# A change to a kernel

A Trainium2 kernel in raw Bass. Each change is traced through the code before it is run; then its result is given, and at the end why.

## The inputs

From the reference program:

~~~python
D_MODEL = 1024
BATCH = 1
SEQ = 128
DEPTH = 2
DEC_BATCH = 1
DEC_SEQ = 512
PAST_LEN = 128
GRID_W = 64
D_HYENA = 512
HYENA_ORDER = 2
HYENA_POS_BANDS = 16
HYENA_POS_DIM = 1 + 2 * HYENA_POS_BANDS
HYENA_FILTER_HIDDEN = 64
HYENA_WINDOW_SHIFT = 0.05
N_HEADS = 8
N_KV_HEADS = 2
HEAD_DIM = 64
ATT_Q = N_HEADS * HEAD_DIM
ATT_KV = N_KV_HEADS * HEAD_DIM
Q_BLOCK = 128
ROPE_THETA = 10000.0
D_SCONV = 512
N_BRANCH = 3
N_EXPERTS = 16
EXPERT_FF = 512
CAPACITY_FACTOR = 2
NORM_EPS = 1e-6
HY_COLS = (HYENA_ORDER + 1) * D_HYENA
ATT_COLS = ATT_Q + 2 * ATT_KV
SC_COLS = 3 * D_SCONV
GATE_COLS = N_BRANCH * D_MODEL
D_IN = HY_COLS + ATT_COLS + SC_COLS + GATE_COLS
F32 = jnp.float32
kernel_name = 'hybrid_diffusion_hyena_gqa_shortconv_ecmoe_step'
~~~

The reference program's inputs, by name, type and shape:

~~~text
x_prompt: float32 [1, 128, 1024]
x_sample: float32 [1, 512, 1024]
cache_k: float32 [1, 2, 128, 2, 64]
cache_v: float32 [1, 2, 128, 2, 64]
c: float32 [1, 1024]
c_ctx: float32 [1024]
mod_w: float32 [2, 1024, 6144]
mod_b: float32 [2, 6144]
norm1_w: float32 [2, 1024]
norm2_w: float32 [2, 1024]
w_in: float32 [2, 1024, 6912]
hy_short_w: float32 [2, 3, 1536]
hy_short_b: float32 [2, 1536]
hy_w1: float32 [2, 33, 64]
hy_b1: float32 [2, 64]
hy_w2: float32 [2, 64, 64]
hy_b2: float32 [2, 64]
hy_w3: float32 [2, 64, 2048]
hy_b3: float32 [2, 2048]
hy_decay: float32 [2, 2048]
hy_bias: float32 [2, 2, 512]
q_norm_w: float32 [2, 64]
k_norm_w: float32 [2, 64]
sc_w: float32 [2, 3, 512]
sc_b: float32 [2, 512]
w_br_a: float32 [2, 512, 1024]
w_br_b: float32 [2, 512, 1024]
w_br_c: float32 [2, 512, 1024]
w_o: float32 [2, 1024, 1024]
router_w: float32 [2, 1024, 16]
exp_w_gate: float32 [2, 16, 1024, 512]
exp_w_up: float32 [2, 16, 1024, 512]
exp_w_down: float32 [2, 16, 512, 1024]
~~~

## The kernel

This version passes the check below. Parts that the changes do not touch are left out, as marked.

~~~python
from contextlib import ExitStack
import concourse.bass as bass
import numpy as np
from concourse import mybir
ACT = mybir.ActivationFunctionType
ALU = mybir.AluOpType
AX = mybir.AxisListType
F32 = mybir.dt.float32
F32R = mybir.dt.float32r
P = 128
D = 1024
KC = D // P
DEPTH = 2
LI, LS = 128, 512
T = LI + LS
NT = T // P
GROUPS = ((0, 0, LI), (1, LI, T))
HALVES = ((0, T // 2), (T // 2, T))
FRONT, BACK, BACK_R = 56 * 256, 85 * 256 + 128, 50 * 256
DH = 512
NE = 16
EPS = 1e-6
SHIFT = 0.05
HD = 64
NQ, NKV = 8, 2
QK = (NQ + NKV) * HD
QKV = QK + NKV * HD
PAST = 128
POS = 33
FH = 64
CAP = (2 * LI // NE, 2 * LS // NE)
SLOTS = CAP[0] + CAP[1]
ITEM = 2048
SLOT = 4
N_MOD, N_FILT, N_HY, N_SC, N_QKV, N_GATE, N_BR, N_WO, N_EXP = 24, 3, 6, 6, 3, 12, 6, 4, 96
P_MOD = 1
P_DFT = P_MOD + N_MOD
# ... lines 38 to 41 left out
P_BR = P_GATE + N_GATE
P_WO = P_BR + N_BR
P_EXP = P_WO + N_WO
ITEMS = P_EXP + N_EXP
# ... lines 46 to 55 left out
def build(nc, a):
    with ExitStack() as ctx:
        def sb(name, shape):
            return ctx.enter_context(nc.sbuf_tensor(name, shape, F32))
        def sem(name):
            return ctx.enter_context(nc.semaphore(name))
        ring = sb("ring", [P, SLOT, ITEM])
        X = sb("X", [P, KC, T])
        ident = sb("ident", [P, P])
# ... lines 65 to 71 left out
        csi = sb("csi", [P, 2, P])
        cfi = sb("cfi", [P, 2, P])
# ... lines 74 to 77 left out
        cs = sb("cs", [P, KC, 32])
# ... lines 79 to 95 left out
        back = sb("back", [P, BACK])
        ps = ctx.enter_context(nc.psum_tensor("ps", [P, 8, 512], F32))
        def region(kb, shape, parts=P, r=False):
            n = int(np.prod(shape))
            o = int(kb * 256)
            if o < FRONT:
                mem, size = (front_r if r else front), FRONT
            else:
                mem, size, o = (back_r if r else back), (BACK_R if r else BACK), o - FRONT
            assert o + n <= size, (kb, shape)
            v = mem[0:parts, o:o + n]
            names = "abcd"[:len(shape)]
            if len(shape) == 1:
                return v
            return v.rearrange(f"p ({' '.join(names)}) -> p {' '.join(names)}",
                               **{names[i]: shape[i] for i in range(len(shape) - 1)})
        def region_r(kb, shape):
            return region(kb, shape, r=True)
        W2 = region_r(40, [2, 2, 1024])
        zfeat = region(88, [T], POS)
        w3 = region(91, [2048], FH + 1)
# ... lines 117 to 127 stand in the diff
        u_tm, x1_tm = region(86, [NT, DH]), region(96, [NT, DH])
        qkv = region(106, [NT, QKV])
        raw, cv = region(121, [2, T + 3]), region(126.25, [2, T + 1])
        ubuf, rstd = region(131.5, [2, T]), region(131.5, [T])
        sgb = region(136.5, [2, T])
        prep, prep2 = region(121, [2, QK]), region(126.25, [2, QK])
        qT, kT, qj = region(0, [4, T]), region(10, [P + PAST + LS]), region(13, [T])
# ... lines 135 to 144 stand in the diff
        sgin, mtmp = region(106, [4, T]), region(116, [2, T])
        h, sq2, rstd2 = region(0, [KC, T]), region(56, [KC, T]), region(131.5, [T])
        h2_hi, h2_lo = region_r(20, [NT, D]), region_r(56, [NT, D])
        Ps, Pi = region_r(40, [4, NE * HD]), region_r(76, [NE, 32])
        PTs, PTc = region_r(78, [8, LS]), region_r(94, [4, P])
        xs = region(96, [KC, NE, SLOTS])
# ... lines 151 to 160 left out
        landed = [sem(f"item_landed{s}") for s in range(SLOT)]
        item_used = sem("item_used")
        phase = sem("phase")
        cond_in, consts = sem("cond_in"), sem("consts")
        waited = sem("waited")
        lay_net, lay = sem("network_loaded"), sem("layer_vectors")
        s_cs, s_csz = sem("silu_cond"), sem("cs_zeroed")
        modrow_sb, modcol_ready, modcol_read = sem("modrow_sb"), sem("modcol_ready"), sem("modcol_read")
        f_mm, f_arg, f_sin, f_win, f_winread = sem("f_mm"), sem("f_arg"), sem("f_sin"), sem("f_win"), sem("f_winread")
# ... lines 170 to 176 stand in the diff
        OP_Y, OP_M, OP_T = KC, KC + 12, KC + 12 + KC
        OP, OP_HI = OP_T, OP_T + 2 * NT
        o_hi, o_lo = sem("outputs_hi"), sem("outputs_lo")
        w_hi, w_lo = sem("weights_hi"), sem("weights_lo")
        chunk_ready = sem("chunk_ready")
        act_freed, dve_freed = sem("act_freed"), sem("dve_freed")
        conv_done, tr_ready, tr_evac, pads = sem("conv_done"), sem("tr_ready"), sem("tr_evac"), sem("pads_zeroed")
        prep_done = sem("prep_done")
        qs_ready, qrt = sem("q_squares"), sem("q_root")
        sg_ready, sg_free = sem("sg_ready"), sem("sg_free")
        sg_stored = [sem(f"sg_stored{i}") for i in range(2)]
        cache_st = sem("cache_stored")
        a_tr, a_trev, a_ctx = sem("a_tr"), sem("a_tr_evac"), sem("ctx_loaded")
        a_qj, a_s, a_max, a_exp, a_norm, a_pt, a_ptev, a_pv, a_pvev = (sem(n) for n in (
# ... lines 191 to 196 stand in the diff
            "r_lg", "r_sub", "r_exp", "r_aff", "r_affT", "r_aft", "r_mask", "r_maskT", "r_mt", "r_pos", "r_P"))
        t_ready, t_evac, g_ready, g_evac, g_zero = (sem(n) for n in (
            "t_ready", "t_evac", "g_ready", "g_evac", "yc_zeroed"))
        e_x, e_up, e_silu, e_hid, e_t, e_hidT, e_yev, e_ycev = (sem(n) for n in (
            "e_x", "e_up", "e_silu", "e_hid", "e_t", "e_hidT", "e_yev", "e_ycev"))
        e_hlo, e_whi, e_wlo, e_used = sem("e_hidT_lo"), sem("e_weights_hi"), sem("e_weights_lo"), sem("e_quarter_used")
        c_ready, c_read = sem("c_ready"), sem("c_read")
        out_st = sem("out_stored")
        block = ctx.enter_context(nc.Block())
        def apart(eng):
            eng.sem_inc(waited, 1)
        def end_phase(eng, l, n):
            eng.drain().then_inc(phase, 1)
            eng.wait_ge(phase, l * (4 * PHASES) + 4 * (n + 1))
            apart(eng)
        def tok(b):
            return ps[:, 2 * b:2 * b + 2, :].rearrange("p a n -> p (a n)")[:, 384:1024]
# ... lines 214 to 217 left out
        def half_item(u):
# ... lines 219 to 222 left out
            kc = 4 if P_BR <= p < P_WO else KC
# ... lines 224 to 230 left out
        def wait_half_used(eng, l, u):
            if u < UNITS1:
                eng.wait_ge(chunk_ready, l * CHUNKS + half_chunk(u))
            elif u < UNITS1 + 2 * N_BR:
                eng.wait_ge(mg_ready, l * MG + 2 * (u - UNITS1) + 2)
            else:
                eng.wait_ge(mg_ready, l * MG + 24 + u - UNITS1 - 2 * N_BR + 1)
# ... lines 238 to 244 left out
        def freed_by(c):
            def kind(x):
                return "act" if x < 12 or (x - 12) % 6 < 2 or x >= 24 else "dve"
# ... lines 248 to 253 stand in the diff
                eng.wait_ge(act_freed, l * A_FREED + n)
            else:
                eng.wait_ge(dve_freed, l * 8 + n)
# ... lines 257 to 265 left out
        def wait_chunk(eng, l, c):
# ... lines 267 to 269 left out
        def _(sp):
            for s in range(SLOT):
                sp.dma_start(ring[:, s, :], a["stream"][s]).then_inc(landed[s], 16)
            with sp.Fori(1, LAPS * DEPTH) as lap:
                for s in range(SLOT):
                    sp.wait_ge(item_used, lap * SLOT + (s + 1 - SLOT))
                    sp.dma_start(ring[:, s, :], a["stream"][lap * SLOT + s]).then_inc(landed[s], 16)
        @block.gpsimd
        def _(pool):
            pairs = [(tneg, "tneg"), (cfi, "cfi"), (X, "x"), (onesm, "onesm"), (ident, "ident"), (rope, "rope"),
                     (csi, "csi"), (ones1, "ones1"), (utri, "utri"), (iota, "iota")]
            for dst, name in pairs:
# ... lines 282 to 294 stand in the diff
                with pool.Fori(0, 12) as g:
                    for i in range(2):
# ... lines 297 to 307 left out
                apart(pool)
                end_phase(pool, l, 1)
# ... lines 310 to 321 stand in the diff
                    if n >= 4:
                        pool.wait_ge(mg_read, l * MG + n - 3)
                        apart(pool)
                    pool.dma_start(sgin[:, n % 4, :], a["gates"][8 * br + 4 * half + m]).then_inc(sg_in[n % 4], 16)
                for i in range(4, PHASES):
                    if i == 7:
                        pool.memset(yc, 0.0).then_inc(g_zero, 1)
                        with pool.Fori(0, NE // 4) as b:
                            for ee in range(4):
                                pool.wait_ge(item_used, l * ITEMS + b * 24 + (P_EXP + 6 * ee - 8))
# ... lines 332 to 338 left out
        def _(pe):
            def item(l, p, j=0):
                pe.wait_ge(landed[p % SLOT], l * (16 * LAPS) + j * 16 + 16 * (p // SLOT + 1))
                return ring[:, p % SLOT, :]
# ... lines 343 to 353 left out
            def half_ready(l, u):
                pe.wait_ge(w_lo, l * UNITS + u + 1)
                if u % 2:
                    pe.sem_inc(item_used, 1)
            def mean_square(l, src, n):
                for k in range(KC):
                    pe.wait_ge(s_sq, l * 16 + 8 * n + k + 1)
                    for c0, c1 in HALVES:
                        mm = pe.matmul(tokh(0)[:, c0:c1], onesm[:], src[:, k, c0:c1], start=k == 0, stop=k == KC - 1)
                mm.then_inc(s_ms, 1)
            for _ in range(4):
                pe.drain().then_inc(e_used, 1)
            pe.wait_ge(cond_in, 32)
# ... lines 367 to 373 stand in the diff
                        pe.wait_ge(modcol_read, l * N_MOD + 4 * it + s + 3)
                        for c in range(2):
                            mm = pe.matmul(ps[:, 2 + s % 2, 2 * c:2 * c + 2], mrow[:, s, P * c:P * c + P], sel[:],
# ... lines 377 to 389 left out
                def network(n):
                    apart(pe)
                    w, src = ((fw[0:POS, 0:FH], zfeat), (fw[:, FH:2 * FH], fh1))[n]
# ... lines 393 to 412 left out
                for t in range(NT):
                    taps(2 * t)
                    taps(2 * t + 1)
                    if t < 4:
# ... lines 417 to 435 stand in the diff
                def h_part(part, k):
                    return (h_hi, h_lo)[part][:, k, :]
                def transposes(c):
                    pe.wait_ge(conv_done, l * 12 + c + 1)
# ... lines 440 to 448 stand in the diff
                    if c >= 3:
                        wait_chunk_freed(pe, l, c - 3)
# ... lines 451 to 543 left out
                with pe.Fori(1, 3) as j:
                    heads(j, False, False)
                heads(3, False, True)
                for kt in range(NT):
                    values(3, 1, kt)
# ... lines 549 to 592 stand in the diff
                    if n % 2 == 0:
                        half_ready(l, UNITS1 + n // 2)
                    if n >= 4:
# ... lines 596 to 643 left out
                for n in range(3 * KC):
# ... lines 645 to 647 left out
                    bank = ps[:, n % 4, :]
# ... lines 649 to 728 left out
                for m in range(KC):
# ... lines 730 to 732 left out
                    tb = tok(m % 4)
# ... lines 734 to 745 left out
        def _(act):
            def copy(o, i):
                return act.activation(o, i, ACT.Copy)
            def split(l, u):
                p, src = half_item(u)
# ... lines 751 to 753 left out
            def split_first(l, u):
                p, src = half_item(u)
                act.wait_ge(landed[p % SLOT], l * (16 * LAPS) + 16 * (p // SLOT + 1))
                copy(half_dst(u, 0), src).then_inc(w_hi, 1)
            def norm(l, n, squares, root, dst):
# ... lines 759 to 765 left out
                for k in range(KC):
                    act.wait_ge(s_xn, l * 16 + 8 * n + k + 1)
                    for g, c0, c1 in GROUPS:
                        x = dst[:, k, c0:c1] if n else h_x[:, k, c0:c1]
                        ins = act.activation(dst[:, k, c0:c1], x, ACT.Identity, bias=mod[:, 24 * n + k, g:g + 1])
                    ins.then_inc(s_h if n else x_hi, 1)
# ... lines 772 to 775 left out
            act.activation(cs[:, :, 0:2], cond[:], ACT.Silu).then_inc(s_cs, 1)
# ... lines 777 to 779 left out
            act.drain().then_inc(e_ycev, 1)
            for _ in range(2):
# ... lines 782 to 788 stand in the diff
                                 (rw[:], a["router"][l]), (qkw[:], a["qkw"][l])):
                    act.dma_start(dst, src).then_inc(lay, 16)
                act.wait_ge(landed[0], l * (16 * LAPS) + 16)
                copy(w3, ring[0:FH + 1, 0, :]).then_inc(item_used, 1)
                def modulation(it):
                    for s in range(4):
                        act.wait_ge(item_used, l * ITEMS + P_MOD + 4 * it + s + 1)
                        act.wait_ge(modcol_read, l * N_MOD + 4 * it + s + 1)
                        copy(mrow[:, s, :], ps[:, s % 2, 0:256]).then_inc(modrow_sb, 1)
                def sine(n, dst):
                    act.wait_ge(f_arg, l * 2 + n + 1)
                    act.activation(dst[0:FH, :], farg, ACT.Sin).then_inc(f_sin, 1)
# ... lines 801 to 806 left out
                for t in range(NT):
                    if t:
                        act.wait_ge(f_tapsread, l * 10 + 2 * t)
# ... lines 810 to 823 stand in the diff
                def evac_tr(c):
                    act.wait_ge(tr_ready, l * 8 + c + 1)
                    dst = (u_tm, x1_tm)[c // 4][:, :, P * (c % 4):P * (c % 4) + P]
                    src = ps[:, 6:8, :].rearrange("p a n -> p (a n)")[:, 0:T].rearrange("p (t n) -> p t n", t=NT)
                    copy(dst, src).then_inc(tr_evac, 1)
# ... lines 829 to 859 left out
                def turn(it, last):
                    for n in range(8):
# ... lines 862 to 864 left out
                        p, src = half_item(32 + n)
# ... lines 866 to 878 left out
                def exp(j, u):
# ... lines 880 to 882 left out
                    src = ps[:, 2 * (u % 2):2 * (u % 2) + 2, :].rearrange("p a n -> p (a n)")[:, 0:n]
# ... lines 884 to 911 left out
                with act.Fori(1, 3) as j:
                    heads(j, False, False)
# ... lines 914 to 919 stand in the diff
                    copy(m_hi[c // 4][:, c % 4, :], merged[:, c, :]).then_inc(x_hi, 1)
                for br in range(3):
                    if br < 2:
                        split_first(l, UNITS1 + br)
                    for k in range(4):
                        copy(Y_hi[:, br, k, :], Y3[:, br, k, :]).then_inc(x_hi, 1)
# ... lines 926 to 952 left out
                with act.Fori(0, NE // 4) as b:
                    for ee in range(4):
# ... lines 955 to 963 left out
                        def quarter_hi(v):
                            p, src = quarter_item(ee, v)
# ... lines 966 to 988 left out
        def _(dve):
            settle = dve.drain
            def split(l, u):
                src = half_item(u)[1]
                dve.wait_ge(w_hi, l * UNITS + u + 1)
                dve.tensor_tensor(half_dst(u, 1), src, half_dst(u, 0).bitcast(F32), ALU.subtract).then_inc(w_lo, 1)
            def norm(l, n, root, dst):
                def lo(k):
                    dve.wait_ge(x_hi, l * OP_HI + k + 1)
                    for g, c0, c1 in GROUPS:
                        ins = dve.scalar_tensor_tensor(out=h_lo[:, k, c0:c1], in0=h_x[:, k, c0:c1],
# ... lines 1000 to 1006 left out
                for k in range(KC):
                    for g, c0, c1 in GROUPS:
                        ins = dve.scalar_tensor_tensor(out=dst[:, k, c0:c1], in0=X[:, k, c0:c1],
# ... lines 1010 to 1016 left out
            def residual(src, k, gate):
                for g, c0, c1 in GROUPS:
                    ins = dve.scalar_tensor_tensor(out=X[:, k, c0:c1], in0=src[:, c0:c1],
                                                   scalar=mod[:, gate + k, g:g + 1], in1=X[:, k, c0:c1],
                                                   op0=ALU.mult, op1=ALU.add)
                return ins
            dve.memset(cs[:], 0.0)
            dve.memset(eps[:], EPS)
            settle().then_inc(s_csz, 1)
# ... lines 1026 to 1032 stand in the diff
                dve.tensor_scalar(win, dec, -1.0, None, ALU.mult)
                settle()
                dve.tensor_tensor(dec, dec, win, ALU.max).then_inc(f_dec, 1)
                def modulation(it):
                    for s in range(4):
                        dve.wait_ge(modcol_ready, l * N_MOD + 4 * it + s + 1)
                        n = 8 * it + 2 * s
                        dve.tensor_tensor(mod[:, n:n + 2, :],
                                          ps[:, 2 + s % 2, 0:4].rearrange("p (c g) -> p c g", c=2),
                                          vec[:, n:n + 2].unsqueeze(2).to_broadcast([P, 2, 2]),
                                          ALU.add).then_inc(modcol_read, 1)
# ... lines 1044 to 1056 left out
                def taps(n):
# ... lines 1058 to 1070 left out
                    ins = dve.tensor_tensor(fb[:, t, o, :], fdir[:, 1, :], fdir[:, 0, :], ALU.subtract)
                    if t <= 1:
                        settle()
                        ins = dve.tensor_tensor(fa[0:1, t, o, :], fa[0:1, t, o, :], fbias[:, o, :], ALU.add)
                    ins.then_inc(f_tapsread, 1)
# ... lines 1076 to 1080 left out
                for t in range(NT):
                    taps(2 * t)
# ... lines 1083 to 1088 stand in the diff
                                             in1=vec[:, V_N1 + 8 * n:V_N1 + 8 * n + 8].unsqueeze(2)
                                             .to_broadcast([P, KC, 2]),
                                             op0=ALU.add, op1=ALU.mult)
                end_phase(dve, l, 0)
                dve.wait_ge(consts, N_CONSTS)
                for b in range(2):
                    for c0 in (0, LI + 1, T + 2):
                        ins = dve.memset(raw[:, b, c0:c0 + 1], 0.0)
                ins.then_inc(pads, 1)
# ... lines 1098 to 1100 left out
                def conv(dst, src, w, bias):
                    dve.tensor_scalar(dst, src(1), vec[:, w + 1:w + 2], vec[:, bias:bias + 1], ALU.mult, ALU.add)
                    for tap in (0, 2):
                        settle()
                        ins = dve.scalar_tensor_tensor(out=dst, in0=src(tap), scalar=vec[:, w + tap:w + tap + 1],
                                                       in1=dst, op0=ALU.mult, op1=ALU.add)
                    return ins
                for c in range(24):
# ... lines 1109 to 1111 left out
                    if c < 12:
# ... lines 1113 to 1116 left out
                        ins = conv(cv[:, b, :], lambda i: raw[:, b, i:i + T + 1], V_HYW + 3 * c, V_HYB + c)
# ... lines 1118 to 1130 left out
                    if (c - 12) % 6 < 4:
                        dve.wait_ge(act_freed, l * A_FREED + freed_by(12 + 6 * ((c - 12) // 6) + b)[1])
                        for c0, c1, x in pieces:
                            ins = dve.tensor_tensor(raw[:, b, 1 + c0 + x:1 + c1 + x], tokh(c % 3)[:, c0:c1],
# ... lines 1135 to 1138 left out
                    else:
                        for c0, c1, x in pieces:
                            ins = dve.tensor_tensor(Y3[:, 2, j, c0:c1], tokh(c % 3)[:, c0:c1],
# ... lines 1142 to 1146 left out
                for t in range(NT):
# ... lines 1148 to 1150 left out
                    ins = dve.tensor_reduce(st5[:, t, :], prep[:, t % 2, :].rearrange("p (h d) -> p h d", h=10), AX.X,
# ... lines 1152 to 1195 left out
                def row_max(j, u):
# ... lines 1197 to 1199 left out
                    src = ps[:, 2 * (u % 2):2 * (u % 2) + 2, :].rearrange("p a n -> p (a n)")[:, 0:n]
# ... lines 1201 to 1226 left out
                with dve.Fori(0, 3) as j:
                    heads(j, False)
                heads(3, True)
                end_phase(dve, l, 2)
# ... lines 1231 to 1254 stand in the diff
                        dve.wait_ge(x_hi, l * OP_HI + OP_Y + 4 * br + k + 1)
                        dve.tensor_tensor(Y_lo[:, br, k, :], Y3[:, br, k, :], Y_hi[:, br, k, :].bitcast(F32),
                                          ALU.subtract).then_inc(x_lo, 1)
                def merged_lo(c):
                    dve.wait_ge(x_hi, l * OP_HI + OP_M + c + 1)
                    dve.tensor_tensor(m_lo[:, c, :], merged[:, c, :], m_hi[c // 4][:, c % 4, :].bitcast(F32),
                                      ALU.subtract).then_inc(x_lo, 1)
# ... lines 1262 to 1264 left out
                for n in range(24):
# ... lines 1266 to 1269 left out
                    dst = mtmp[:, n % 2, :] if br else merged[:, c, :]
                    ins = dve.tensor_tensor(dst, tokh(n % 4), sgin[:, n % 4, :], ALU.mult)
                    if br:
                        settle()
                        ins = dve.tensor_tensor(merged[:, c, :], merged[:, c, :], dst, ALU.add)
# ... lines 1275 to 1299 left out
                def token_lo(n):
                    dve.wait_ge(x_hi, l * OP_HI + OP_T + n + 1)
                    cols = slice(512 * (n % 2), 512 * (n % 2) + 512)
# ... lines 1303 to 1337 left out
                for n in range(3 * KC):
# ... lines 1339 to 1343 left out
                    else:
                        ins = dve.tensor_copy(xs[:, k, :, CAP[1]:SLOTS],
# ... lines 1346 to 1350 left out
                with dve.Fori(0, NE // 4) as b:
                    for ee in range(4):
                        p0 = P_EXP + 6 * ee
                        def hidden(hf):
                            dve.wait_ge(e_silu, l * 2 * NE + b * 8 + (2 * ee + hf + 1))
                            dve.wait_ge(item_used, l * ITEMS + b * 24 + (p0 + 2 * hf + 2))
                            cols = slice(256 * hf, 256 * hf + 256)
# ... lines 1358 to 1385 left out
                def outputs_lo(m):
                    cols = slice(P * m, P * m + P)
# ... lines 1388 to 1392 left out
                for m in range(KC):
# ... lines 1394 to 1396 left out
                    residual(tok(m % 4), m, 40).then_inc(c_read, 1)
                end_phase(dve, l, 8)
CONSTS = ("ident", "onesm", "ones1", "utri", "sel", "zfeat", "tneg", "rope", "iota", "csi", "cfi", "cs")
def constants():
    f = np.float32
    out = {"ident": np.eye(P), "onesm": np.full((P, P), 1 / D), "ones1": np.ones((P, P)),
           "utri": np.triu(np.ones((P, P)), 1), "iota": np.tile(np.arange(1, HD + 1), (P, 1))}
    sel = np.zeros((P, 2))
    for g in range(2):
# ... lines 1406 to 1418 stand in the diff
    ar, ac = (n // 64)[:, None] * inv, (n % 64)[:, None] * inv
    cosv = np.concatenate([np.cos(ar), np.cos(ar), np.cos(ac), np.cos(ac)], 1)
    sinv = np.concatenate([-np.sin(ar), np.sin(ar), -np.sin(ac), np.sin(ac)], 1)
    out["rope"] = np.stack([x.reshape(4, P, HD).transpose(1, 0, 2) for x in (cosv, sinv)], 1)
    def tables(L):
        k = np.arange(L) + 0.5
        th, ph = np.pi * np.outer(k, k) / L, np.pi * np.outer(np.arange(L), k) / L
# ... lines 1426 to 1433 stand in the diff
    def columns(dst, m, width, kc):
        for i in range(m.shape[1] // width):
            dst[i] = m[:, i * width:(i + 1) * width].reshape(kc, P, width).transpose(1, 0, 2).reshape(P, -1)
    heads = np.concatenate([np.concatenate([np.arange(HD) + HD * j, np.arange(HD) + HD * (4 + j)])
                            for j in range(4)])
    for l in range(DEPTH):
# ... lines 1440 to 1464 left out
def kernel(**inputs):
# ... lines 1466 to 1495 left out
    args = {k: nc.dram_tensor(f"in_{k}", v.shape, F32, kind="ExternalInput").ap() for k, v in arrays.items()}
    args["kspec"] = nc.dram_tensor("kspec", [2, NT, 2, P, DH], F32, kind="Internal").ap()
    args["gates"] = nc.dram_tensor("gates", [24, P, T], F32, kind="Internal").ap()
    for name, shape in (("y", [P, KC, T]), ("new_k", [DEPTH, SEQ_C, P]), ("new_v", [DEPTH, SEQ_C, P])):
        args[name] = nc.dram_tensor(f"out_{name}", shape, F32, kind="ExternalOutput").ap()
# ... lines 1501 to 1505 left out
~~~

## The check

Each version is built for the chip and then run in the instruction-level simulator with its race detector on. The run must end, and the outputs must be finite and agree with the reference within bounds. A version can fail by a data race, a semaphore race, a deadlock, NaN or inf, wrong values, a read of memory that it has not written, or a refusal by the build. The simulator fills memory that was never written with NaN and refuses most reads of bytes that still belong to an earlier tile.

## Change 1, to the kernel above

~~~diff
--- before.py
+++ after.py
@@ -117,11 +117,12 @@
         fa, fb = region(0, [NT, 2, DH]), region(20, [NT, 2, DH])
         win, dec = region(40, [2048]), region(48, [2048])
         fdir = region(56, [2, DH])
-        kout = region(60, [4, DH])
+        kout = region(60, [2, 2, DH])
+        kodd = region(81, [2, DH])
         farg, frnd = region(68, [T], FH), region(70.5, [T], FH)
         fh1, fh2 = region(73, [T], FH), region(75.5, [T], FH + 1)
         fbias = region(78, [2, DH], 1)
-        mrow = region(82, [4, 256])
+        mrow = region(85, [4, 256])
         h_hi, h_lo, h_x = region_r(0, [KC, T]), region_r(20, [KC, T]), region(20, [KC, T])
         Y3 = region(56, [3, 4, T])
         sq = region(56, [KC, T])
@@ -135,10 +136,11 @@
         ctxv = region(15.5, [P])
         PT, PTi = region(16, [2, NT, LS]), region(36, [2, P])
         Pb = region(37, [2, T])
-        Kb = region(0, [NT, 2, DH])
-        Yb = region(20, [NT, 2, DH])
-        CS = region(40, [2, 4, DH])
-        ytmp = region(106, [4, DH])
+        Kp, Kb = region(0, [2, DH]), region(4, [2, 2, 2, DH])
+        Yp, Yb = region(20, [2, DH]), region(24, [2, 2, 2, DH])
+        CSF, CSB = region(40, [2, 4, 256]), region(48, [2, 2, DH])
+        yodd = region(106, [2, 2, DH])
+        ysum, ymul = region(114, [2, 2, DH]), region(122, [4, 2, DH])
         Y_hi, Y_lo = region_r(0, [3, 4, T]), region_r(56, [3, 4, T])
         merged, m_lo = region(86, [KC, T]), region_r(86, [KC, T])
         m_hi = [region_r(30, [4, T]), region_r(0, [4, T])]
@@ -170,7 +172,8 @@
         f_ones, f_dec = sem("f_ones"), sem("f_dec")
         f_taps, f_tapsread = sem("f_taps"), sem("f_taps_read")
         k_ready, k_evac = sem("k_ready"), sem("k_evac")
-        k_stored = [sem(f"k_stored{i}") for i in range(4)]
+        k_odd, k_first = sem("k_odd_copied"), sem("k_prompt_evac")
+        k_stored = [sem(f"k_stored{i}") for i in range(2)]
         s_sq, s_ms, s_rt, s_rstd, s_xn, s_h = (sem(n) for n in (
             "squares", "mean_square", "root", "rstd_ready", "x_normed", "h_ready"))
         x_hi, x_lo = sem("operand_hi"), sem("operand_lo")
@@ -191,6 +194,7 @@
             "a_qj", "a_scores", "a_max", "a_exp", "a_norm", "a_pt", "a_ptev", "a_pv", "a_pvev"))
         cs_loaded, k_loaded, k_free = sem("cs_loaded"), sem("k_loaded"), sem("k_free")
         y_fwd, y_mul, y_inv, y_out = sem("y_fwd"), sem("y_mul"), sem("y_inv"), sem("y_out")
+        y_odd, y_sum = sem("y_odd_copied"), sem("y_summed")
         sg_in = [sem(f"sg_in{i}") for i in range(4)]
         mg_ready, mg_read, MG = sem("merge_ready"), sem("merge_read"), 24 + KC
         r_lg, r_sub, r_exp, r_aff, r_affT, r_aft, r_mask, r_maskT, r_mt, r_pos, r_P = (sem(n) for n in (
@@ -248,6 +252,11 @@
             me = kind(c)
             return me, sum(kind(x) == me for x in range(c + 1))
         A_FREED = 12 + 4 + 9
+        def wait_spectrum(eng, l, n):
+            if n % 5:
+                eng.wait_ge(k_evac, l * 8 + n - n // 5)
+            else:
+                eng.wait_ge(k_first, l * 2 + n // 5 + 1)
         def wait_chunk_freed(eng, l, c):
             who, n = freed_by(c)
             if who == "act":
@@ -282,13 +291,14 @@
                 pool.dma_start(dst[:], a[name]).then_inc(consts, 16)
             for i in range(2):
                 pool.drain().then_inc(sg_free, 1)
-            with pool.Fori(0, DEPTH) as l:
-                for n in range(20):
-                    pool.wait_ge(k_evac, l * 20 + n + 1)
+            for l in range(DEPTH):
+                for n in range(10):
+                    o, u = n // 5, n % 5
+                    wait_spectrum(pool, l, n)
                     apart(pool)
-                    pool.dma_start(a["kspec"][n // 10, (n % 10) // 2, n % 2],
-                                   kout[:, n % 4, :]).then_inc(k_stored[n % 4], 16)
-                for i in range(4):
+                    dst = a["kspec"][o, 1 + 2 * ((u - 1) // 2):3 + 2 * ((u - 1) // 2), (u - 1) % 2] if u else a["kspec"][o, 0]
+                    pool.dma_start(dst.rearrange("i p n -> p i n"), kout[:, n % 2]).then_inc(k_stored[n % 2], 16)
+                for i in range(2):
                     pool.wait_ge(k_stored[i], l * 80 + 80)
                     apart(pool)
                 end_phase(pool, l, 0)
@@ -310,12 +320,13 @@
                 pool.dma_start(kT[:, P:P + PAST], a["ctx_k"][l]).then_inc(a_ctx, 16)
                 pool.dma_start(ctxv, a["ctx_v"][l]).then_inc(a_ctx, 16)
                 end_phase(pool, l, 2)
-                pool.dma_start(CS, a["cs"]).then_inc(cs_loaded, 16)
+                pool.dma_start(region(40, [4096]), a["cs"]).then_inc(cs_loaded, 16)
                 for o in range(2):
                     if o:
-                        pool.wait_ge(y_mul, l * 10 + 5)
+                        pool.wait_ge(y_mul, l * 6 + 3)
                         apart(pool)
-                    pool.dma_start(Kb, a["kspec"][o].rearrange("c r p n -> p c r n")).then_inc(k_loaded, 16)
+                    pool.dma_start(region(0, [NT, 2, DH]),
+                                   a["kspec"][o].rearrange("c r p n -> p c r n")).then_inc(k_loaded, 16)
                 end_phase(pool, l, 3)
                 for n in range(24):
                     half, br, m = n // 12, n % 12 // 4, n % 4
@@ -367,7 +378,7 @@
             pe.wait_ge(s_cs, 1)
             for _ in range(2):
                 pe.drain().then_inc(a_pv, 1)
-            with pe.Fori(0, DEPTH) as l:
+            for l in range(DEPTH):
                 def modulation(it):
                     def turn(s):
                         pe.wait_ge(modrow_sb, l * N_MOD + 4 * it + s + 5)
@@ -417,19 +428,23 @@
                         modulation(2 + t)
                 pe.wait_ge(modrow_sb, l * N_MOD + N_MOD + 4)
                 pe.wait_ge(consts, N_CONSTS)
-                cf = [item(l, P_DFT + r).rearrange("p (t k) -> p t k", t=4) for r in range(2)]
+                cf = [item(l, P_DFT + r)[:, 0:1024].rearrange("p (t k) -> p t k", t=4) for r in range(2)]
                 pe.wait_ge(f_tapsread, l * 10 + 10)
-                for n in range(20):
-                    o, kc, r = n // 10, n % 10 // 2, n % 2
-                    src = (fa, fb)[r]
+                for n in range(10):
+                    o, u = n // 5, n % 5
+                    b = 2 * (n % 2)
                     if n >= 2:
-                        pe.wait_ge(k_evac, l * 20 + n - 1)
-                    if kc == 0:
-                        mm = pe.matmul(ps[:, n % 2, :], cfi[:, r, :], src[:, 0, o, :], start=True, stop=True)
-                    for t in range(4 if kc else 0):
-                        mm = pe.matmul(ps[:, n % 2, :], cf[r][:, t, P * (kc - 1):P * kc], src[:, 1 + t, o, :],
-                                       start=t == 0, stop=t == 3)
-                    mm.then_inc(item_used if n >= 18 else k_ready, 1)
+                        wait_spectrum(pe, l, n - 2)
+                    if u == 0:
+                        for r in range(2):
+                            mm = pe.matmul(ps[:, b + r, :], cfi[:, r, :], (fa, fb)[r][:, 0, o, :], start=True, stop=True)
+                    else:
+                        kt, r = (u - 1) // 2, (u - 1) % 2
+                        for odd in (1, 0):
+                            for t in range(2):
+                                mm = pe.matmul(ps[:, b + odd, :], cf[r][:, 2 * odd + t, P * kt:P * kt + P],
+                                               (fa, fb)[r][:, 1 + 2 * odd + t, o, :], start=t == 0, stop=t == 1)
+                    mm.then_inc(item_used if n >= 8 else k_ready, 1)
                 end_phase(pe, l, 0)
                 mean_square(l, sq, 0)
                 pe.wait_ge(s_rt, l * 2 + 1)
@@ -440,9 +455,9 @@
                     if c:
                         pe.wait_ge(tr_evac, l * 8 + c)
                     for t in range(NT):
-                        x0 = P * t + (t > 0)
-                        mm = pe.transpose(ps[:, 6 + t // 4, P * (t % 4):P * (t % 4) + P], cv[:, c % 2, x0:x0 + P],
-                                          ident[:])
+                        x0 = LI + 1 + 256 * ((t - 1) % 2) + (t - 1) // 2
+                        cols = slice(x0, x0 + 255, 2) if t else slice(0, P)
+                        mm = pe.transpose(ps[:, 6 + t // 4, P * (t % 4):P * (t % 4) + P], cv[:, c % 2, cols], ident[:])
                     mm.then_inc(tr_ready, 1)
                 for c in range(24):
                     half_ready(l, c)
@@ -549,44 +564,52 @@
                 end_phase(pe, l, 2)
                 pe.wait_ge(cs_loaded, l * 16 + 16)
                 for o in range(2):
-                    if o:
-                        pe.wait_ge(y_out, l * 9 + 5)
-                    for kc in range(NT):
-                        n = 5 * o + kc
-                        if kc >= 4:
-                            pe.wait_ge(y_mul, l * 10 + n - 3)
+                    def forward(kt):
+                        for odd in range(2):
+                            if o and kt == 0:
+                                pe.wait_ge(y_out, l * 5 + 2 + 3 * odd)
+                            for r in range(2):
+                                for t in range(2):
+                                    mm = pe.matmul(ps[:, 4 * kt + 2 * odd + r, :], CSF[:, r, 2 * odd + t, P * kt:P * kt + P],
+                                                   u_tm[:, 1 + 2 * odd + t, :], start=t == 0, stop=t == 1)
+                        mm.then_inc(y_fwd, 1)
+                    def inverse(kt, tiles):
+                        pe.wait_ge(y_mul, l * 6 + 3 * o + kt + 1)
+                        for m in tiles:
+                            for odd in range(2):
+                                if not o and odd != m // 2:
+                                    continue
+                                for r in range(2):
+                                    first, last = kt + r == 0, kt + r == 2
+                                    if o == 0:
+                                        mm = pe.matmul(ps[:, m, :], CSB[:, kt, r, P * m:P * m + P], Yb[:, kt, odd, r, :],
+                                                       start=first, stop=last)
+                                    else:
+                                        mm = pe.matmul(ps[:, m, 256 * odd:256 * odd + 256],
+                                                       Yb[:, kt, odd, r, P * m:P * m + P],
+                                                       CSB[:, kt, r, 256 * odd:256 * odd + 256],
+                                                       start=first and odd == 0, stop=last and odd == 1)
+                            if kt:
+                                mm.then_inc(y_inv, 1)
+                    forward(0)
+                    forward(1)
+                    pe.wait_ge(y_sum, l * 4 + 2 * o + 2)
+                    for r in range(2):
+                        mm = pe.matmul(ps[:, 4 + r, :], csi[:, r, :], u_tm[:, 0, :], start=True, stop=True)
+                    mm.then_inc(y_fwd, 1)
+                    inverse(0, range(4))
+                    inverse(1, range(2))
+                    pe.wait_ge(y_mul, l * 6 + 3 * o + 3)
+                    if o == 0:
                         for r in range(2):
-                            bank = 2 * (kc % 4) + r
-                            if kc == 0:
-                                mm = pe.matmul(ps[:, bank, :], csi[:, r, :], u_tm[:, 0, :], start=True, stop=True)
-                            for t in range(4 if kc else 0):
-                                mm = pe.matmul(ps[:, bank, :], CS[:, r, t, P * (kc - 1):P * kc], u_tm[:, 1 + t, :],
-                                               start=t == 0, stop=t == 3)
-                        mm.then_inc(y_fwd, 1)
-                    pe.wait_ge(y_mul, l * 10 + 5 * o + 5)
-                    for m in range(NT - o):
-                        n = 5 * o + m
-                        if m >= 2:
-                            pe.wait_ge(y_out, l * 9 + n - 1)
-                        b = 2 * (m % 2)
-                        if o == 0 and m == 0:
+                            mm = pe.matmul(ps[:, 6, :], csi[:, r, :], Yp[:, r, :], start=r == 0, stop=r == 1)
+                    else:
+                        for m in range(4):
                             for r in range(2):
-                                mm = pe.matmul(ps[:, b, :], csi[:, r, :], Yb[:, 0, r, :], start=r == 0, stop=r == 1)
-                        elif o == 0:
-                            for kc in range(4):
-                                for r in range(2):
-                                    mm = pe.matmul(ps[:, b, :], CS[:, r, kc, P * (m - 1):P * m], Yb[:, 1 + kc, r, :],
-                                                   start=kc + r == 0, stop=kc + r == 4)
-                        else:
-                            tb = tok(m % 2)
-                            for r in range(2):
-                                pe.matmul(tb[:, 0:LI], Yb[:, 0, r, P * m:P * m + P], csi[:, r, :], start=r == 0,
-                                          stop=r == 1)
-                            for kc in range(4):
-                                for r in range(2):
-                                    mm = pe.matmul(tb[:, LI:T], Yb[:, 1 + kc, r, P * m:P * m + P], CS[:, r, kc, :],
-                                                   start=kc + r == 0, stop=kc + r == 4)
-                        mm.then_inc(y_inv, 1)
+                                mm = pe.matmul(ps[:, 6, P * m:P * m + P], Yp[:, r, P * m:P * m + P], csi[:, r, :],
+                                               start=r == 0, stop=r == 1)
+                    mm.then_inc(y_inv, 1)
+                    inverse(1, range(2, 4))
                 end_phase(pe, l, 3)
                 for n in range(24):
                     half, br, m = n // 12, n % 12 // 4, n % 4
@@ -782,7 +805,7 @@
                 act.drain().then_inc(a_exp, 1)
             act.drain().then_inc(a_ptev, 1)
             act.drain().then_inc(a_pvev, 1)
-            with act.Fori(0, DEPTH) as l:
+            for l in range(DEPTH):
                 for dst, src in ((fw[:], a["fw"][l]), (zfeat, a["zfeat"])):
                     act.dma_start(dst, src).then_inc(lay_net, 16)
                 for dst, src in ((vec[:], a["vec"][l]), (dec, a["decay"][l]), (fbias, a["fbias"][l]),
@@ -810,14 +833,20 @@
                     act.activation(win, dec, ACT.Exp, scale=tneg[:, t:t + 1]).then_inc(f_win, 1)
                     if t < 4:
                         modulation(2 + t)
-                for n in range(20):
-                    if n >= 18:
-                        act.wait_ge(item_used, l * ITEMS + P_DFT + n - 17)
+                for n in range(10):
+                    if n >= 8:
+                        act.wait_ge(item_used, l * ITEMS + P_DFT + n - 7)
                     else:
-                        act.wait_ge(k_ready, l * 18 + n + 1)
-                    if n >= 4:
-                        act.wait_ge(k_stored[n % 4], l * 80 + 16 * (n // 4))
-                    copy(kout[:, n % 4, :], ps[:, n % 2, :]).then_inc(k_evac, 1)
+                        act.wait_ge(k_ready, l * 8 + n + 1)
+                    b = 2 * (n % 2)
+                    if n % 5:
+                        if n >= 2:
+                            wait_spectrum(act, l, n - 2)
+                        copy(kodd[:, n % 2, :], ps[:, b + 1, :]).then_inc(k_odd, 1)
+                    else:
+                        if n >= 2:
+                            act.wait_ge(k_stored[n % 2], l * 80 + 16 * (n // 2))
+                        copy(kout[:, n % 2], ps[:, b:b + 2, :]).then_inc(k_first, 1)
                 end_phase(act, l, 0)
                 norm(l, 0, sq, rstd, h_hi)
                 act.wait_ge(pads, l + 1)
@@ -914,6 +943,12 @@
                 heads(3, False, True)
                 evac_values(3)
                 end_phase(act, l, 2)
+                for n in range(4):
+                    o, kt = n // 2, n % 2
+                    act.wait_ge(y_fwd, l * 6 + 3 * o + kt + 1)
+                    if o:
+                        act.wait_ge(y_sum, l * 4 + n - 1)
+                    copy(yodd[:, kt], ps[:, 4 * kt + 2:4 * kt + 4, :]).then_inc(y_odd, 1)
                 end_phase(act, l, 3)
                 def merged_hi(c):
                     act.wait_ge(mg_read, l * MG + (21 + c - 4 if c >= 4 else 9 + c))
@@ -1026,7 +1061,7 @@
             for _ in range(SLOT):
                 settle().then_inc(modcol_read, 1)
             settle().then_inc(e_yev, 1)
-            with dve.Fori(0, DEPTH) as l:
+            for l in range(DEPTH):
                 dve.wait_ge(lay_net, l * 32 + 32)
                 dve.wait_ge(lay, l * 80 + 80)
                 dve.memset(fh2[FH:FH + 1, :], 1.0).then_inc(f_ones, 1)
@@ -1083,6 +1118,21 @@
                     taps(2 * t + 1)
                     if t < 4:
                         modulation(2 + t)
+                settle()
+                for n in range(10):
+                    if n % 5 == 0:
+                        continue
+                    r = (n % 5 - 1) % 2
+                    dve.wait_ge(k_odd, l * 8 + n - n // 5)
+                    if n >= 2:
+                        dve.wait_ge(k_stored[n % 2], l * 80 + 16 * (n // 2))
+                    even, odd = ps[:, 2 * (n % 2), :], kodd[:, n % 2, :]
+                    dve.tensor_tensor(kout[:, n % 2, 0, :], even, odd, ALU.add)
+                    if r == 0:
+                        ins = dve.tensor_tensor(kout[:, n % 2, 1, :], even, odd, ALU.subtract)
+                    else:
+                        ins = dve.tensor_tensor(kout[:, n % 2, 1, :], odd, even, ALU.subtract)
+                    ins.then_inc(k_evac, 1)
                 settle()
                 for n in range(2):
                     dve.scalar_tensor_tensor(out=ws[:, n], in0=mod[:, 24 * n + 8:24 * n + 16, :], scalar=1.0,
@@ -1231,24 +1281,43 @@
                 for o in range(2):
                     dve.wait_ge(k_loaded, l * 32 + 16 * o + 16)
                     apart(dve)
-                    for kc in range(NT):
+                    for kt in range(2):
                         settle()
-                        dve.wait_ge(y_fwd, l * 10 + 5 * o + kc + 1)
-                        uc, us = ps[:, 2 * (kc % 4), :], ps[:, 2 * (kc % 4) + 1, :]
-                        kr, ki = Kb[:, kc, 0, :], Kb[:, kc, 1, :]
-                        for i, (x, y) in enumerate(((uc, kr), (us, ki), (us, kr), (uc, ki))):
-                            dve.tensor_tensor(ytmp[:, i, :], x, y, ALU.mult)
+                        dve.wait_ge(y_odd, l * 4 + 2 * o + kt + 1)
+                        even = ps[:, 4 * kt:4 * kt + 2, :]
+                        dve.tensor_tensor(ysum[:, 0], even, yodd[:, kt], ALU.add)
+                        dve.tensor_tensor(ysum[:, 1], even, yodd[:, kt], ALU.subtract).then_inc(y_sum, 1)
                         settle()
-                        dve.tensor_tensor(Yb[:, kc, 0, :], ytmp[:, 0, :], ytmp[:, 1, :], ALU.add)
-                        dve.tensor_tensor(Yb[:, kc, 1, :], ytmp[:, 2, :], ytmp[:, 3, :],
-                                          ALU.subtract).then_inc(y_mul, 1)
-                    for m in range(NT - o):
-                        dve.wait_ge(y_inv, l * 9 + 5 * o + m + 1)
+                        for i in range(2):
+                            for j in range(2):
+                                dve.tensor_tensor(ymul[:, 2 * i + j], ysum[:, i],
+                                                  Kb[:, kt, i, j].unsqueeze(1).to_broadcast([P, 2, DH]), ALU.mult)
+                        settle()
+                        dve.tensor_tensor(ysum[:, 0, 0], ymul[:, 0, 0], ymul[:, 1, 1], ALU.add)
+                        dve.tensor_tensor(ysum[:, 0, 1], ymul[:, 0, 1], ymul[:, 1, 0], ALU.subtract)
+                        dve.tensor_tensor(ysum[:, 1, 0], ymul[:, 2, 0], ymul[:, 3, 1], ALU.subtract)
+                        dve.tensor_tensor(ysum[:, 1, 1], ymul[:, 2, 1], ymul[:, 3, 0], ALU.add)
+                        settle()
+                        dve.tensor_tensor(Yb[:, kt, 0], ysum[:, 0], ysum[:, 1], ALU.add)
+                        dve.tensor_tensor(Yb[:, kt, 1], ysum[:, 0], ysum[:, 1], ALU.subtract).then_inc(y_mul, 1)
+                    settle()
+                    dve.wait_ge(y_fwd, l * 6 + 3 * o + 3)
+                    for i in range(2):
+                        dve.tensor_tensor(ymul[:, i], ps[:, 4:6, :], Kp[:, i].unsqueeze(1).to_broadcast([P, 2, DH]), ALU.mult)
+                    settle()
+                    dve.tensor_tensor(Yp[:, 0], ymul[:, 0, 0], ymul[:, 1, 1], ALU.add)
+                    dve.tensor_tensor(Yp[:, 1], ymul[:, 0, 1], ymul[:, 1, 0], ALU.subtract).then_inc(y_mul, 1)
+                    for n, m in enumerate((0, 1, None, 2, 3)):
+                        dve.wait_ge(y_inv, l * 10 + 5 * o + n + 1)
                         if o == 0:
-                            ins = dve.tensor_tensor(u_tm[:, m, :], ps[:, 2 * (m % 2), :], x1_tm[:, m, :], ALU.mult)
+                            t, bank = (0, 6) if m is None else (1 + m, m)
+                            dve.tensor_tensor(u_tm[:, t, :], ps[:, bank, :], x1_tm[:, t, :], ALU.mult).then_inc(y_out, 1)
+                        elif m is None:
+                            gate = Y3[:, 0, :, 0:LI]
+                            dve.tensor_tensor(gate, ps[:, 6, :].rearrange("p (m i) -> p m i", m=4), gate, ALU.mult)
                         else:
-                            ins = dve.tensor_tensor(Y3[:, 0, m, :], tok(m % 2), Y3[:, 0, m, :], ALU.mult)
-                        ins.then_inc(y_out, 1)
+                            gate = Y3[:, 0, m, LI:T].rearrange("p (i q) -> p q i", q=2)
+                            dve.tensor_tensor(gate, ps[:, m, :].rearrange("p (q i) -> p q i", q=2), gate, ALU.mult)
                 end_phase(dve, l, 3)
                 def branch_lo(br):
                     for k in range(4):
@@ -1406,13 +1475,14 @@
         sel[g::32, g] = 1
     out["sel"] = sel
     z, tn = np.zeros((POS, T)), np.zeros((P, NT))
+    halves = np.concatenate([np.arange(0, LS, 2), np.arange(1, LS, 2)])
     for (g, c0, c1), L in zip(GROUPS, (LI, LS)):
-        n = np.arange(L)
+        n = halves if g else np.arange(L)
         bands = np.linspace(1e-4, 15, 16)
         ang = 2 * np.pi * n[:, None] * bands[None] / L
         z[:, c0:c1] = np.concatenate([(n / (L - 1))[:, None], np.cos(ang), np.sin(ang)], 1).T
         for t in range(c0 // P, c1 // P):
-            tn[:, t] = -(np.arange(P) + P * t - c0) / (L - 1)
+            tn[:, t] = -n[P * t - c0:P * t - c0 + P] / (L - 1)
     out["zfeat"], out["tneg"] = z, tn
     n = np.arange(LS)
     inv = 10000.0 ** (-np.arange(0, 32, 2) / 32)
@@ -1426,8 +1496,12 @@
         return np.stack([np.cos(th), np.sin(th)]), np.stack([np.cos(ph), np.sin(ph)]) / L
     (ci, fi), (cl, fl) = tables(LI), tables(LS)
     out["csi"], out["cfi"] = ci.transpose(1, 0, 2), fi.transpose(1, 0, 2)
-    out["cs"] = cl.reshape(2, 4, P, LS).transpose(2, 0, 1, 3)
-    out["cf"] = fl.reshape(2, 4, P, LS).transpose(0, 2, 1, 3).reshape(2, P, ITEM)
+    cl, fl = cl[:, halves, 0:256], fl[:, halves, 0:256]
+    forward = cl.reshape(2, 4, P, 256).transpose(2, 0, 1, 3).reshape(P, -1)
+    back = cl.reshape(2, LS, 2, P).transpose(3, 2, 0, 1).reshape(P, -1)
+    out["cs"] = np.concatenate([forward, back], 1)
+    out["cf"] = np.zeros((2, P, ITEM))
+    out["cf"][:, :, 0:1024] = fl.reshape(2, 4, P, 256).transpose(0, 2, 1, 3).reshape(2, P, 1024)
     return {k: np.ascontiguousarray(v, dtype=f) for k, v in out.items()}
 def weight_stream(w, cf):
     out = np.zeros((DEPTH, ITEMS, P, ITEM), np.float32)
~~~

### Trace

1. Hunks in order.
 - Regions: `kout` becomes [2,2,DH] at 60 (8 units, 60–68); `kodd` [2,DH] at 81 (81–85); `mrow` moves from 82 to 85 (85–89); `Kp`/`Kb`, `Yp`/`Yb`, `CSF`/`CSB`, `yodd`, `ysum`, `ymul` replace `Kb`, `Yb`, `CS`, `ytmp`.
 - Semaphores: `k_odd`, `k_first`, two `k_stored`, `y_odd`, `y_sum`; `wait_spectrum`.
 - Pool: Python loop over layers, 10 stores, new loads of `cs` and `kspec`.
 - PE: Python loop, parity-split filter and signal transforms, strided transposes.
 - ACT: copies to `kodd`, `kout`, `yodd`. DVE: spectrum sums, products, outputs. Host: permuted `zfeat`, `tneg`, `cs`, `cf`.

2. Space, one unit being 256 floats. `zfeat` = region(88,[T],POS) takes 88–90.5; `w3` 91–99. `mrow` at 85 with [4,256] takes 85–89. Does `mrow` overlap `zfeat` at 88–89? `FRONT` is 56*256, and both lie in `back`. `mrow[:, s, :]` with s=3 is unit 88–89, on all 128 partitions or on those the reader uses. `zfeat` is on partitions 0–32, columns 88–90.5. So `mrow` slot 3 and `zfeat` columns 0–255 share bytes.

3. Who uses each first? ACT issues `act.dma_start(dst, src)` for `(zfeat, a["zfeat"])` at layer start, on `lay_net`. PE's `network(0)` reads `zfeat` as `src`. ACT's `modulation(it)` writes `copy(mrow[:, s, :], ps[:, s % 2, 0:256])`, whose source has all partitions. N_MOD is 24, four per `it`, so `it` runs 0 to 5; printed calls in the tap loop are `modulation(2 + t)` for t 0–3, so `modulation(0)` and `modulation(1)` come earlier, in the left-out lines, around the two `sine` calls. If `modulation(0)` runs before `network(0)` has read `zfeat`, slot 3 destroys 256 columns on partitions 0–32.

4. Test the order. Old `mrow` was 82–86, clear of 88. In ACT's printed order, `def modulation`, `def sine`, then six left-out lines (801 to 806), then the tap loop. Two modulations and two sines fit those lines; their interleaving is left out. PE's `network(n)` definition is at 389+, and its calls lie in left-out lines. If the order is network(0), modulation(0), network(1), modulation(1), the read precedes. ACT's copy for s=3 would have to be ordered after the network-0 matmul: ACT `sine(0)` waits `f_arg`, which DVE raises after `f_mm`, so a `sine(0)` ahead of `modulation(0)` closes it. If modulation comes first on PE, `network(0)` reads bytes that slot 3 has overwritten. A second matter is `modrow_sb`: PE waits `modrow_sb >= l*N_MOD + 4*it + s + 5`, so four initial increments exist.

5. Does the offset look deliberate? `kodd` 81–85 pushed `mrow` to 85. What else is near: `fbias` 78–82 on one partition, [2,DH] = 1024 floats = 4 units. `kodd` [2,DH] = 81–85 then overlaps `fbias` 81–82, partition 0. `fbias[:, o, :]` for o=1 is units 80–82. It is read in `taps` for t<=1 by DVE. ACT writes `kodd` slot 0 (81–83) at n=2 (n%5 nonzero and n%2=0), slot 1 at n=1. Before that ACT waits `k_ready`, whose matmuls follow `pe.wait_ge(f_tapsread, l * 10 + 10)`, so every `taps` has read `fbias`. That overlap closes. It shows that overlays here are timed; the `mrow` overlay with `zfeat` may be timed too.

6. Next-layer direction: in layer 1 the `zfeat` load is issued on ACT after `end_phase(act, …)`, and `mrow` reads in layer 0 are over by phase 0. That closes. `mrow` readers: PE's `ps[:, 2 + s % 2]` matmuls, before phase end. `u_tm` 86–96 is written by `evac_tr` after phase 0. `w3` starts at 91, clear of 89.

7. Filter spectrum. `wait_spectrum(l,n)`: n=1→1, 4→4, 6→5, 9→8; `k_first` n=0→1, 5→2. Eight `k_evac` and two `k_first` per layer: consistent. PE `k_ready` gets n 0–7 = 8; ACT waits l*8+n+1. PE at n>=2 waits for n-2 evacuated, banks b, b+1 being free. Banks 0–3: the modulation used 0–3; PE's wait `modrow_sb` 28 covers ACT's reads of banks 0, 1. Banks 2, 3 were read by DVE's `modcol_read`; DVE's last `modulation(5)` comes before its `taps(8)`, so `f_tapsread` 10 covers it. The same wait covers the `tok`/`taps` banks.
 DVE: `k_odd` at n is n-n//5: 1..8; ACT increments in order. `kodd` slot n%2: ACT waits spectrum n-2, for n=2 `k_first` 1 (its own), n=7 `k_first` 2; n=7 uses slot 1, whose earlier user n=5 never wrote `kodd`, n=3 did; `k_evac` for 3 was awaited by ACT at n=5? At n=5 ACT waits `k_stored[1] >= 32`, stores n=1 and 3 done, and store 3 waited `k_evac` 3. Closed.
 DVE for n=2 writes `kout[0]` after `k_stored[0]>=16`. Two DVE adds, with the increment on the second; the first's completion rests on the in-order strict FIFO. `k_stored` per layer: 5 each, 80. DVE reads one PSUM input only: legal. Does DVE observe PE's even bank? `k_odd` follows `k_ready`. Good. For n=8,9 PE increments `item_used` instead, awaited by ACT as `P_DFT + n-7`. Good.

8. Pool store: `a["kspec"][o, 1+2*kt : 3+2*kt, r]` = [2,P,DH] transposed to p i n; matches `kout[:, n%2]`. At u=0, [2,P,DH] over r. `Kb` at 4 as [kt,i,r,DH] matches chunks 1..4. `Kp` chunk 0. `kout` i=1 for cos = even−odd, for sin = odd−even: with frequency index mirrored, cos(π(511.5−k)…)-style parity holds: φ=πn(k+.5)/L, mirror gives (−1)^n cos and −(−1)^n sin, i.e. odd−even. Correct. `fa`/`fb` permutation comes from `zfeat`/`tneg`; `dec` index is per channel. The t<=1 bias row 0 is sample 0 in both groups: stays.

9. Forward signal: th=π(k+.5)(n+.5)/L. Mirror k→L−1−k: angle = π(n+.5) − th; cos→ sin(π(n+.5))sin th = (−1)^n sin th; sin→(−1)^n cos th. So with E/O sums, mirrored cosine = Es−Os, mirrored sine = Ec−Oc. `ysum[:,1]` = (c−,s−). Products: ymul[2i+j] = ysum[i]·K[i][j]. i=0: Yr = c·kr + s·ki; Yi = s·kr − c·ki: from `ymul[0,1] − ymul[1,0]`, right. i=1: uc=s−, us=c−: Yr = s−·kr + c−·ki = ymul[2,1]+ymul[3,0], placed in `ysum[1,1]`; Yi = c−·kr − s−·ki = ymul[2,0] − ymul[3,1], in `ysum[1,0]`. Inverse: even samples need cos·(Yr + Yi') + sin·(Yi + Yr'): `Yb[kt,0]` = sums, r=0: ysum00+ysum10, r=1: 01+11. Right; odd takes differences. DVE add with one PSUM operand: legal.

10. Banks and counts. forward(kt) increments inside the loop level after `for odd`: `mm.then_inc(y_fwd,1)` once per kt; 3 per o, 6 per layer. `y_odd` waits match; ACT `y_odd` 4 per layer; `y_sum` 2 per o. For o=1 ACT waits `y_sum` 1 or 2 before rewriting `yodd[:,kt]`: n=2 → l*4+1, n=3 → +2. Good. PE's `csi` write of banks 4, 5 follows `y_sum` 2, the readers of 4–7 having read; ACT's read of 6, 7 precedes it. inverse(0) writes banks 0–3 after `y_mul` 1: reads of 0–3 preceded. inverse(1,2..3) and bank 6 are free. ymul reads banks 4, 5 before `y_mul` 3.
 `y_inv`: inverse(1,(0,1)) 2, prompt 1, then 2: 5 per o; DVE order (0,1,None,2,3) matches. Bank m accumulates `first` at kt+r=0, `last` at kt+r=2 with kt=1,r=1; nothing clears it in between. o=1 start only at odd=0: the bank's bits clear, then odd=1 overwrites. Good. Prompt o=1: start per m in bank 6, each group finished before the next.
 o=1 `forward(0)` waits `y_out` 2 for odd=0 (tiles 1,2), 5 for odd=1; banks 0,1 read by then, banks 2,3 by 5. forward(1)'s 4–7 has 5. `Kb` reload waits `y_mul` 3.

11. `u_tm` tiles: transpose takes x0 = LI+1+256*((t−1)%2)+(t−1)//2, step 2, so t=1,2 even, t=3,4 odd; end x0+255 covers 128. Gate `Y3` view (i q)→q i matches the parity halves of bank m. o=0 uses u_tm 1+m. `cs` columns: 2048 + 2048 = 4096, with CSF [2,4,256] and CSB [2,2,512] fitting. Back transposition (p, kt, r, n)? `cl.reshape(2,LS,2,P).transpose(3,2,0,1)` gives P,kt,r,LS. Right. But `cl[:, halves, 0:256]` takes sample rows, and th is symmetric. `fl` has row sample, column k: right.
 Space: ymul 122–138, BACK top 141.5; fits. It overlays `prep`, `rstd`, which phase ends separate; `Y3` starts 56 and is 30 long, ending at 86; `sgb` is the earlier phase.

12. Unrolled layer loops: `l` becomes an int in waits and indices; forms such as `a["router"][l]` still hold. The doubled instruction stream shares static code only. `kodd` 81–85 against `Y3` (56–86) and `sq`, phase-separated; `k_evac` reads done before `end_phase`, DVE drains.

13. Weighing. All printed counts close. The remaining hazard is `mrow` slot 3 over `zfeat`, decided by PE's hidden order of `network(0)` and `modulation(0)`. The printed definition puts `modulation` before `sine`, and a first `sine(0)` would order the write after the read; PE has `modulation` defined before `network` as well, and DVE's initial `modcol_read` credits suit either order. Four later modulations are paired with taps, two with the networks; the natural pairing is a network followed by its modulation, the overlay being consistent with a deliberately timed arena as `fbias` shows. The forecast is a pass, with a race on `zfeat` as the main risk.

Verdict before the run: it passes the check (chance of passing: 60 in 100).

### Result

The version passed the check. It also gave the right result on a Trainium2 chip.

## Why change 1 passed

A near version failed with a data race:

~~~text
PsumBankConflict: PSUM bank conflict (core 0): PE WRITE(ps) and the earlier DVE READ(ps) both use PSUM bank 6, partitions 0-31, and nothing orders them: the earlier instruction is DVE instruction #480 and engine PE is only synchronized with DVE instructions through #479.
Prior Instruction I-13968 : DVE TensorTensor wait:S[y_inv]>=5 out=[dt.float32@back_set+7680:[[21888, 128], [1, 512]]] in=[dt.float32@ps_set+3072:[[4096, 128], [1, 512]], dt.float32@back_set+10240:[[21888, 128], [1, 512]]] op=AluOpType.mult  update:S[y_out]++1
[cut]
~~~

From that version to this one (the hunks that bear on the fault; 2 others are left out):

~~~diff
--- before.py
+++ after.py
@@ -568,5 +568,5 @@
                         for odd in range(2):
                             if o and kt == 0:
-                                pe.wait_ge(y_out, l * 5 + 2 + 2 * odd)
+                                pe.wait_ge(y_out, l * 5 + 2 + 3 * odd)
                             for r in range(2):
                                 for t in range(2):
@@ -595,11 +595,9 @@
                     forward(1)
                     pe.wait_ge(y_sum, l * 4 + 2 * o + 2)
-                    if o:
-                        pe.wait_ge(y_out, l * 5 + 5)
                     for r in range(2):
                         mm = pe.matmul(ps[:, 4 + r, :], csi[:, r, :], u_tm[:, 0, :], start=True, stop=True)
                     mm.then_inc(y_fwd, 1)
-                    inverse(0)
-                    inverse(1)
+                    inverse(0, range(4))
+                    inverse(1, range(2))
                     pe.wait_ge(y_mul, l * 6 + 3 * o + 3)
                     if o == 0:
@@ -1309,19 +1308,15 @@
                     dve.tensor_tensor(Yp[:, 0], ymul[:, 0, 0], ymul[:, 1, 1], ALU.add)
                     dve.tensor_tensor(Yp[:, 1], ymul[:, 0, 1], ymul[:, 1, 0], ALU.subtract).then_inc(y_mul, 1)
-                    for m in range(4):
-                        dve.wait_ge(y_inv, l * 10 + 5 * o + m + 1)
+                    for n, m in enumerate((0, 1, None, 2, 3)):
+                        dve.wait_ge(y_inv, l * 10 + 5 * o + n + 1)
                         if o == 0:
-                            ins = dve.tensor_tensor(u_tm[:, 1 + m, :], ps[:, m, :], x1_tm[:, 1 + m, :], ALU.mult)
+                            t, bank = (0, 6) if m is None else (1 + m, m)
+                            dve.tensor_tensor(u_tm[:, t, :], ps[:, bank, :], x1_tm[:, t, :], ALU.mult).then_inc(y_out, 1)
+                        elif m is None:
+                            gate = Y3[:, 0, :, 0:LI]
+                            dve.tensor_tensor(gate, ps[:, 6, :].rearrange("p (m i) -> p m i", m=4), gate, ALU.mult)
                         else:
                             gate = Y3[:, 0, m, LI:T].rearrange("p (i q) -> p q i", q=2)
-                            ins = dve.tensor_tensor(gate, ps[:, m, :].rearrange("p (q i) -> p q i", q=2), gate, ALU.mult)
-                        if o == 0:
-                            ins.then_inc(y_out, 1)
-                    dve.wait_ge(y_inv, l * 10 + 5 * o + 5)
-                    if o == 0:
-                        dve.tensor_tensor(u_tm[:, 0, :], ps[:, 6, :], x1_tm[:, 0, :], ALU.mult).then_inc(y_out, 1)
-                    else:
-                        gate = Y3[:, 0, :, 0:LI]
-                        dve.tensor_tensor(gate, ps[:, 6, :].rearrange("p (m i) -> p m i", m=4), gate, ALU.mult)
+                            dve.tensor_tensor(gate, ps[:, m, :].rearrange("p (q i) -> p q i", q=2), gate, ALU.mult)
                 end_phase(dve, l, 3)
                 def branch_lo(br):
~~~

The riskiest place is PSUM bank 6 between the two orders. At `o` = 0, DVE reads `ps[:, bank, :]` with bank 6 for the prompt tile into `u_tm[:, 0, :]`. At `o` = 1, `forward(1)` writes bank 4 + 2 + 0 = 6.

The line that keeps this right is `pe.wait_ge(y_out, l * 5 + 2 + 3 * odd)`. Before `forward(0)` takes its odd half, PE waits for all five `y_out` increments, so every `o` = 0 read of banks 0–3 and 6 is done before `forward(1)`.

The near version waited `2 + 2 * odd`, which is 4, and its wait for 5 stood after `forward(1)`. Its DVE read bank 6 last, after `y_inv` 5. The message shows that instruction: input at ps element 3072 = 6 × 512, output at `back_set+7680`, which is `u_tm` tile 0, with `S[y_out]++1`. PE was ordered only through #479. The PE write is likely the matmul of `forward(1)` with `odd` = 1, `r` = 0; the message does not print it.

The first wait of 2 also holds in the new order: tiles 1 and 2 come first, so banks 0 and 1 are read and `u_tm` 1 and 2 are written. The rule comes from the message; the Trainium skill's PSUM page agrees, saying that two engines on one bank and quadrant at once raise an error.

The trace in hindsight. The forecast was right. Step 10 decided it: it counted five `y_inv` per order, found that `forward(0)` at `o` = 1 waits for `y_out` 2 at odd=0 and 5 at odd=1, and carried the 5 on to banks 4–7. It did not single out the DVE read of bank 6, though its counts cover it.

Steps 4 and 13 rested on left-out lines: where `modulation(0)` and `modulation(1)` stand beside `network(0)`, given that `mrow` slot 3 (88–89) shares bytes with `zfeat` (88–90.5). Step 13 filled that in with a guess about "natural pairing". The simulator pass, with the race detector on, settles that doubt for the simulated run; the chip's right result stands as separate evidence.

To carry over. When a loop that refills PSUM banks is reordered against its readers, list for each bank its last read and check that a wait that covers that read (for its increment, or for one ordered after it) precedes the first matmul into the bank, including banks read for an odd tile such as the prompt's.
